# A change to a kernel

A Trainium2 kernel in Tile. Each change is traced through the code before it is run; then its result is given, and at the end why.

## The inputs

From the reference program:

~~~python
D_MODEL = 1024
BATCH = 1
SEQ = 4096
DEPTH = 2
DEC_BATCH = 8
DEC_SEQ = 1
PAST_LEN = 8192
PAGE_SIZE = 128
W_POOL = D_MODEL // 2
W_CONV = D_MODEL // 2
POOL_WINDOWS = (2, 4, 8, 16)
N_POOL_GROUPS = len(POOL_WINDOWS)
POOL_GROUP = W_POOL // N_POOL_GROUPS
POOL_BUF = max(POOL_WINDOWS) - 1
CONV_WIDTH = 3
CONV_BUF = CONV_WIDTH - 1
IN0_COLS = 2 * W_POOL + 4 * W_CONV
EVEN_SPLITS = (W_POOL, 2 * W_POOL, 2 * W_POOL + W_CONV, 2 * W_POOL + 2 * W_CONV, 2 * W_POOL + 3 * W_CONV)
N_HEADS = 16
HEAD_DIM = 64
N_KV_HEADS = 4
GROUP = N_HEADS // N_KV_HEADS
WINDOW = 128
BLOCK = 128
ROPE_THETA = 10000.0
ATTN_W = N_HEADS * HEAD_DIM
KV_W = N_KV_HEADS * HEAD_DIM
IN1_COLS = 2 * ATTN_W + 2 * KV_W
ODD_SPLITS = (ATTN_W, ATTN_W + KV_W, ATTN_W + 2 * KV_W)
RMS_EPS = 1e-6
N_EVEN = (DEPTH + 1) // 2
N_ODD = DEPTH // 2
kernel_name = "hybrid_pool_conv_swa_decoder_step"
_drawn_inputs = setup_inputs
def setup_inputs(seed: int = 0) -> dict:
    key = jax.random.key(seed)
    ks = jax.random.split(key, 20)
    win_buf = min(WINDOW, PAST_LEN)
    nrm = jax.random.normal
    return {
        "x_prompt": nrm(ks[0], (BATCH, SEQ, D_MODEL), jnp.float32),
        "x_sample": nrm(ks[1], (DEC_BATCH, DEC_SEQ, D_MODEL), jnp.float32),
        "state_pool": nrm(ks[2], (N_EVEN, DEC_BATCH, POOL_BUF, W_POOL), jnp.float32),
        "state_conv": nrm(ks[3], (N_EVEN, DEC_BATCH, CONV_BUF, W_CONV), jnp.float32),
        "cache_k": nrm(ks[4], (N_ODD, DEC_BATCH, win_buf, N_KV_HEADS, HEAD_DIM), jnp.float32),
        "cache_v": nrm(ks[5], (N_ODD, DEC_BATCH, win_buf, N_KV_HEADS, HEAD_DIM), jnp.float32),
        "norm_g": 1.0 + 0.02 * nrm(ks[6], (DEPTH, D_MODEL), jnp.float32),
        "w_in_even": nrm(ks[7], (N_EVEN, D_MODEL, IN0_COLS), jnp.float32) * D_MODEL ** -0.5,
        "pool_w": nrm(ks[8], (N_EVEN, N_POOL_GROUPS, POOL_GROUP, POOL_GROUP), jnp.float32) * POOL_GROUP ** -0.5,
        "pool_scale": 1.0 + 0.02 * nrm(ks[9], (N_EVEN, W_POOL), jnp.float32),
        "conv_w": nrm(ks[10], (N_EVEN, CONV_WIDTH, W_CONV), jnp.float32) * CONV_WIDTH ** -0.5,
        "w_out_even": nrm(ks[11], (N_EVEN, W_POOL + W_CONV, D_MODEL), jnp.float32) * (W_POOL + W_CONV) ** -0.5,
        "w_in_odd": nrm(ks[12], (N_ODD, D_MODEL, IN1_COLS), jnp.float32) * D_MODEL ** -0.5,
        "q_norm_g": 1.0 + 0.02 * nrm(ks[13], (N_ODD, HEAD_DIM), jnp.float32),
        "k_norm_g": 1.0 + 0.02 * nrm(ks[14], (N_ODD, HEAD_DIM), jnp.float32),
        "attn_sinks": 0.5 * nrm(ks[15], (N_ODD, N_HEADS), jnp.float32),
        "w_out_odd": nrm(ks[16], (N_ODD, ATTN_W, D_MODEL), jnp.float32) * ATTN_W ** -0.5,
    }
def setup_inputs(seed=0):
    import zlib
    import numpy as np
    out = dict(_drawn_inputs(seed))
    spreads = {}
    factors = {'pool_scale': 8.0, 'q_norm_g': 29.152, 'k_norm_g': 8.586, 'attn_sinks': 200.0}
    for name, (base, spread) in spreads.items():
        noise = np.random.default_rng([zlib.crc32(name.encode()), seed]).standard_normal(out[name].shape)
        drawn = base * np.exp(spread * noise) if base else spread * noise
        out[name] = __import__('jax').numpy.asarray(drawn.astype(out[name].dtype))
    for name, factor in factors.items():
        out[name] = (out[name] * factor).astype(out[name].dtype)
    return out
~~~

## The kernel

This version passes the check below. Parts that the changes do not touch are left out, as marked.

~~~python
from contextlib import ExitStack
import concourse.bass as bass
import concourse.tile as tile
from concourse import mybir
from concourse.masks import make_identity
from concourse._compat import with_exitstack
F32 = mybir.dt.float32
F32R = mybir.dt.float32r
U8 = mybir.dt.uint8
AF = mybir.ActivationFunctionType
ALU = mybir.AluOpType
AX = mybir.AxisListType
PSUM = bass.MemoryType.PSUM
DRAM = bass.MemoryType.DRAM
P = 128
# ... lines 16 to 21 left out
NH = 16
NKV = 4
HD = 64
CB = 4
NCH = NB // CB
# ... lines 27 to 30 left out
KC = 4
FZ = 2
AHEAD = 3
LEAD = 8
T_AT = (1, 3, 4, 5, 9, 11, 12, 14)
XL_LEAD, XN_LEAD, NORM_LAG = 18, 8, 4
Q0_AT, Q1_AT = (1, 4, 6, 11), (2, 4, 8, 14)
K_AT, KT_AT = (1, 5, 10, 11), (4, 9, 12, 14)
Y_STEP = 3
EARLY = 8
PACE = (0.75, 0.9, 0.8, 1.0, 1.05)
PACE0 = (1.05, 0.95, 0.95)
PACE7 = (1.0, 1.0, 1.1, 0.95)
PROBS, OUT = 2, 3
ORDER = "op-0-q1-"
SB = 3
@with_exitstack
def hybrid_kernel(
    ctx: ExitStack,
    tc: tile.TileContext,
    x_prompt, x_sample, state_pool, state_conv, cache_k, cache_v, norm_g, w_in_even, pool_w,
    pool_scale, conv_w, w_out_even, w_in_odd, q_norm_g, k_norm_g, attn_sinks, w_out_odd, rope_cs,
    y_prompt, y_sample, npool_p, npool_s, nconv_p, nconv_s, nk_p, nv_p, nk_s, nv_s,
):
    nc = tc.nc
    act, dve, pool, pe, sp = nc.scalar, nc.vector, nc.gpsimd, nc.tensor, nc.sync
    def f(ap):
        return ap.bitcast(F32)
    def acopy(out, in_):
        return act.activation(out, in_, AF.Copy)
    def sub(out, a, b):
        return dve.tensor_tensor(out=out, in0=a, in1=b, op=ALU.subtract)
    def add(out, a, b):
        return dve.tensor_tensor(out=out, in0=a, in1=b, op=ALU.add)
    def mul(out, a, b):
        return dve.tensor_tensor(out=out, in0=a, in1=b, op=ALU.mult)
    def split(hi, lo, src):
        acopy(hi, src)
        sub(lo, src, f(hi))
    xp_flat = x_prompt.rearrange("a t d -> (a t) d")
    yp_flat = y_prompt.rearrange("a t d -> (a t) d")
    xs_flat = x_sample.rearrange("b a d -> (b a) d")
    ys_flat = y_sample.rearrange("b a d -> (b a) d")
    cst = ctx.enter_context(tc.tile_pool(name="cst", bufs=1))
    dram = ctx.enter_context(tc.tile_pool(name="dram", bufs=1, space=DRAM))
    x1d = [dram.tile([P, D], F32, tag=f"x1_{i}", name=f"x1_{i}") for i in range(NB)]
    ident = cst.tile([P, P], F32, tag="ident", name="ident")
    make_identity(nc, ident)
    mh = cst.tile([P, 8], F32, tag="mh", name="mh")
    pool.memset(mh, -0.5)
    x1s = dram.tile([NS, D], F32, tag="x1s", name="x1s")
# ... lines 82 to 87 stand in the diff
        return [(w, c0, k) for k in range(KT)]
    def z_cols(pairs):
        return [("z", zp, k2) for zp in pairs for k2 in range(4)]
    def granule(key):
        kind, c, k = key
        if kind == "z":
            e0 = 1536 + c * 256
            return w_in1[:, 2 * k:2 * k + 2, e0:e0 + 256], [2 * k, 2 * k + 1]
        if kind == "in":
            return w_in1[:, k, c:c + 512], [k]
        return w_out1[:, k, c:c + 512], []
    wq = {key: dram.tile([P, 2, 512], F32, tag=f"wq{i}", name=f"wq{i}") for i, key in enumerate(
        z_cols(range(4)) + cols("in", 0) + cols("in", 1024) + cols("in", 512) + cols("out", 0)
        + cols("out", 512))}
    NOSYNC = mybir.DependencyInfo(mybir.DependencyClass.NoSync, mybir.DependencyReason.DATA)
    order = []
    def rstd(ssq, n, w, scale, eps, sm, tag):
        t = sm.tile([P, w], F32, tag=f"{tag}t", name=f"{tag}t")
        r = sm.tile([P, w], F32, tag=f"{tag}r", name=f"{tag}r")
        i = pool.tensor_scalar(out=t[:n], in0=ssq, scalar1=scale, scalar2=eps, op0=ALU.mult,
                               op1=ALU.add)
        if 0 < len(order) < 6:
            tc.add_manual_dep(i.ins, order[-1].ins.name, NOSYNC, reason="one chain after another")
        order.append(pool.tensor_tensor(out=r[:n], in0=t[:n], in1=mh[:n, :w], op=ALU.pow))
        return r
    def bcast_rows(row, n):
        return row.partition_broadcast(n)
    def normed(xt, ht, n, gb, sm, junk=None):
        ss = sm.tile([P, 1], F32, tag="ss", name="ss")
        if junk is None:
            act.activation(ht[:n], xt[:n], AF.Square, accum_out=ss[:n])
        else:
            act.activation(junk, xt.rearrange("p (k c) -> p k c", c=P), AF.Square, accum_out=ss)
        r = rstd(ss[:n], n, 1, 1.0 / D, EPS, sm, "rn")
        dve.scalar_tensor_tensor(out=ht[:n], in0=xt[:n], scalar=r[:n, 0:1], in1=gb[:n],
                                 op0=ALU.mult, op1=ALU.mult)
    def to_channels(ht, tr_pool, hh, hl, c0):
        for half in range(2):
            tr = tr_pool.tile([P, 4, P], F32, tag="tr", name="tr")
            for k in range(4):
                kt = 4 * half + k
                pe.transpose(tr[:, k, :], ht[:, kt * P:(kt + 1) * P], ident)
            ks = slice(4 * half, 4 * half + 4)
            split(hh[:, ks, c0:c0 + P], hl[:, ks, c0:c0 + P], tr)
    def samples_to_channels(ht, tr_pool, tag="tr"):
        tr = tr_pool.tile([P, 4, P], F32, tag=tag, name="trs")
        v = tr.rearrange("p a b -> p (a b)")[:, :KT * NS].rearrange("p (k s) -> p k s", s=NS)
        for kt in range(KT):
            pe.transpose(v[:, kt, :], ht[:NS, kt * P:(kt + 1) * P], ident[:NS, :NS])
        return v
    with ExitStack() as l1:
        wp = l1.enter_context(tc.tile_pool(name="wp1", bufs=1))
        hp = l1.enter_context(tc.tile_pool(name="hp1", bufs=1))
        yp = l1.enter_context(tc.tile_pool(name="yp1", bufs=1))
        xp = l1.enter_context(tc.tile_pool(name="xp1", bufs=2))
        tp = l1.enter_context(tc.tile_pool(name="tp1", bufs=2))
# ... lines 144 to 162 left out
        def parts(raw, eng=None):
            wh = wp.tile([P, 2, 4, P], F32R, tag="wh", name="wh", bufs=3)
            wl = wp.tile([P, 2, 4, P], F32R, tag="wl", name="wl", bufs=3)
            n = raw.shape[1]
            acopy(wh[:, :n], raw)
            (eng or dve).tensor_tensor(out=wl[:, :n], in0=raw, in1=f(wh[:, :n]), op=ALU.subtract)
            return wh, wl
        def raw_tile(name="wr"):
            return wp.tile([P, 2, 4, P], F32, tag="wr", name=name, bufs=3)
        def load_block(eb):
            raw = raw_tile()
            sp.dma_start(raw.rearrange("p a k e -> p (a k) e"), w_in[:, :, eb * P:(eb + 1) * P])
            return raw
        first_w = []
        def block_parts(eb, odd):
            return parts(first_w.pop(0) if first_w else load_block(eb), pool if odd else None)
        BLOCKS = [b for g in range(4) for b in ((g, 4 + g), (12 + g, 16 + g), (20 + g, 8 + g))]
        summed = []
        def make_sums(pair):
            ra, rb = (load_block(e) for e in BLOCKS[pair])
            s12, s34 = (xp.tile([P, 2, 4, P], F32, tag="x", name=n, bufs=2) for n in ("s12", "s34"))
            pool.tensor_tensor(out=s12[:, 1], in0=rb[:, 0], in1=rb[:, 1], op=ALU.add)
            pool.tensor_tensor(out=s12[:, 0], in0=s12[:, 1], in1=ra[:, 0], op=ALU.subtract)
            pool.tensor_tensor(out=s34[:, 0], in0=ra[:, 0], in1=rb[:, 0], op=ALU.subtract)
            pool.tensor_tensor(out=s34[:, 1], in0=ra[:, 1], in1=s12[:, 0], op=ALU.subtract)
            summed.append((ra, rb, s12, s34))
        def operands(ci, pair):
            if ci > 1:
                out = [parts(load_block(BLOCKS[pair][0]))]
                for i in range(2):
                    raw = raw_tile()
                    sp.dma_start(raw, wsc[pair][:, 2 * i:2 * i + 2])
                    out.append(parts(raw))
                raw = raw_tile()
                e0 = BLOCKS[pair][1] * P
                sp.dma_start(raw[:, 0], w_in[:, 4:8, e0:e0 + P])
                out.append(parts(raw[:, 0:1]))
                return out
            if not summed:
                make_sums(pair)
            ra, rb, s12, s34 = summed.pop()
            out = [parts(ra), parts(s12), parts(s34), parts(rb[:, 1:2])]
            sp.dma_start(wsc[pair][:, 0:2], s12)
            sp.dma_start(wsc[pair][:, 2:4], s34)
            if pair + 1 < len(BLOCKS):
                make_sums(pair + 1)
            return out
        todo = list(wq)
        loaded, parted = [], []
        def conv_load():
            if todo:
                key = todo.pop(0)
                t = xp.tile([P, 2, 512], F32R, tag="x", name="cv", bufs=2)
                raw = f(t[:, 1])
# ... lines 217 to 232 stand in the diff
                parted.append((key, t))
        def conv_store():
            if parted:
                key, t = parted.pop(0)
                sp.dma_start(wq[key], f(t))
        def load_out(src):
            raw = wp.tile([P, 2, 512], F32, tag="wr", name="wro", bufs=3)
            sp.dma_start(raw, src)
            wh = wp.tile([P, 2, 512], F32R, tag="wh", name="who", bufs=3)
            wl = wp.tile([P, 2, 512], F32R, tag="wl", name="wlo", bufs=3)
            split(wh, wl, raw)
            return wh, wl
        def setup():
            pw = tp.tile([P, 4, P], F32, tag="b12", name="pw", bufs=1)
            sp.dma_start(pw, pool_w[0].rearrange("g c e -> c g e"))
            split(pwh, pwl, pw)
            with nc.allow_non_contiguous_dma(reason="small per-channel vectors"):
                sp.dma_start(psc, pool_scale[0].rearrange("(g p) -> p g", p=P))
                sp.dma_start(cw, conv_w[0].rearrange("k (g p) -> p k g", p=P))
            for i in range(15):
                pool.memset(rc[:, i:i + 1], 1.0 / (i + 1))
            pool.memset(ucar, 0.0)
            pool.memset(vcar, 0.0)
        def setup_sample():
            sp_raw = tp.tile([P, 512], F32, tag="b12", name="sp_raw", bufs=1)
            sp.dma_start(sp_raw[:120], state_pool[0].rearrange("b r c -> (b r) c"))
            trp = pt.tile([P, 4, P], F32, tag="tr", name="tr")
            for g in range(4):
                pe.transpose(trp[:, g, :120], sp_raw[:120, g * P:(g + 1) * P], ident[:120, :120])
            for g in range(4):
                acopy(stp[:, g, :, 0:15], trp[:, g, :120].rearrange("p (b r) -> p b r", r=15))
            sc_raw = tp.tile([P, 512], F32, tag="b12", name="sc_raw", bufs=1)
            sp.dma_start(sc_raw[:16], state_conv[0].rearrange("b r c -> (b r) c"))
            trc = pt.tile([P, 4, P], F32, tag="tr", name="tr")
            for g in range(4):
                pe.transpose(trc[:, g, :16], sc_raw[:16, g * P:(g + 1) * P], ident[:16, :16])
            for g in range(4):
                acopy(stc[:, g, :, 0:2], trc[:, g, :16].rearrange("p (b r) -> p b r", r=2))
            sp.dma_start(npool_s[0][:, 0:14], state_pool[0][:, 1:15])
            sp.dma_start(nconv_s[0][:, 0:1], state_conv[0][:, 1:2])
        def x_norm0(xt, n, junk):
            ss = sm.tile([P, 1], F32, tag="ss", name="ss")
            act.activation(junk[:n], xt[:n].rearrange("p (k c) -> p k c", c=junk.shape[-1]),
                           AF.Square, accum_out=ss[:n])
            r = rstd(ss[:n], n, 1, 1.0 / D, EPS, sm, "rn")
            dve.scalar_tensor_tensor(out=xt[:n], in0=xt[:n], scalar=r[:n, 0:1], in1=gb[:n],
                                     op0=ALU.mult, op1=ALU.mult)
        def prep0():
            n = L0_CHUNKS[0][1]
            both = [yp.tile([P, KT, 2 * n], F32R, tag=t, name=f"{t}0") for t in ("yh", "yl")]
            hh, hl = (t[:, :, 0:n] for t in both)
# ... lines 284 to 289 left out
        def prep(ci):
            t0, n = L0_CHUNKS[ci]
            last = ci == len(L0_CHUNKS) - 1
            np2 = -(-n // 256)
            N = n // 2 + (NS // 2 if last else 0)
# ... lines 295 to 299 left out
            def operand_cols(c0, w, quad):
# ... lines 301 to 303 left out
                def part(i, t):
                    split(th[:, i, :, cs], tl[:, i, :, cs], t)
                b12 = temp("b12", 1)
                acopy(b12, quad(0, 1))
                q = quad(0, 0)
                split(bh[:, 0, :, cs], bl[:, 0, :, cs], q)
                t1 = temp("t4", 2)
                sub(t1, b12, q)
                q = quad(1, 1)
                split(bh[:, 2, :, cs], bl[:, 2, :, cs], q)
                t2 = temp("t4", 2)
                sub(t2, q, t1)
                part(0, t1)
                t3 = temp("t4", 2)
                sub(t3, q, b12)
# ... lines 319 to 321 left out
                split(bh[:, 1, :, cs], bl[:, 1, :, cs], q)
                t4 = temp("t4", 2)
                sub(t4, q, t2)
# ... lines 325 to 331 left out
                    sp.dma_start(xt[:m], xp_flat[r0:r0 + m, :])
                    junk = tl[:, 2 * j:2 * j + 2] if m == P else tl
                    junk = junk[:, :, :, i * P:i * P + m]
                    x_norm0(xt, m, junk.rearrange("p o k n -> p (o k) n"))
                    xs.insert(0, xt)
                def quad(k, j):
                    tr = pt.tile([P, 4, P], F32, tag="tr", name="tr")[:, :, :m]
                    for q in range(4):
                        kt = 4 * k + q
                        pe.transpose(tr[:, q, :], xs[j][:m, kt * P:(kt + 1) * P], ident[:m, :m])
                    return tr
                operand_cols(i * P, m, quad)
                if i < np2 - 1:
                    yield
            if last:
                xs1 = xp.tile([P, D], F32, tag="x", name="xs1", bufs=2)
                sp.dma_start(xs1[:NS], xs_flat)
                sj = xp.tile([P, KT, P], F32, tag="x", name="sj", bufs=2)
                x_norm0(xs1, NS, sj)
                v = samples_to_channels(xs1, pt)
                h = NS // 2
                operand_cols(n // 2, h, lambda k, j: v[:, 4 * k:4 * k + 4, j * h:j * h + h])
            yield
        def mixers(ci, X, yh, yl, side=iter(())):
            t0, n = L0_CHUNKS[ci]
            plain = ci == 0
            last = ci == len(L0_CHUNKS) - 1
            NP = 1 if plain else 2
            L = n // NP
            hs = NS // 2 if last else 0
            w = WX = L + hs
            if plain:
                hh, hl = X
            else:
                bh, bl, th, tl = X
                B = {"B11": (bh, bl, 0), "B21": (bh, bl, 1), "B22": (bh, bl, 2), "T1": (th, tl, 0),
                     "T2": (th, tl, 1), "T3": (th, tl, 2), "T4": (th, tl, 3)}
            def bank(name):
                return pb.tile([P, 512], F32, tag="b", name=name)[:, :w]
            def pair(i, blocks, out11, out12, out22, mid=None):
                if plain:
                    for e in range(2):
                        wh, wl = block_parts(blocks[e], e == 1)
                        ps = bank("ps")
                        for kt in range(KT):
                            for k, (u_, v_) in enumerate(((wh, hh), (wh, hl), (wl, hh))):
                                pe.matmul(ps, lhsT=u_[:, kt // 4, kt % 4, :], rhs=v_[:, kt, :],
                                          start=kt == 0 and k == 0, stop=kt == KT - 1 and k == 2)
                        if e == 0:
                            out11(ps, None)
                            if mid is not None:
# ... lines 383 to 391 stand in the diff
                    xh, xl, o = B[b]
                    for kt in range(4):
                        for i, (u_, v_) in enumerate(((wh, xh), (wh, xl), (wl, xh))):
                            pe.matmul(ps, lhsT=u_[:, at, kt, :], rhs=v_[:, o, kt, :],
                                      start=start and kt == 0 and i == 0, stop=kt == 3 and i == 2,
# ... lines 397 to 427 stand in the diff
                if b is None:
                    acopy(out, a)
                else:
                    add(out, a, b)
            def put_y(kt, pi, fn):
                y = tp.tile([P, WX], F32, tag="dy", name="y")
                fn(y)
                put_split(kt, pi, y)
            def put_split(kt, pi, y):
                for o, i, m in ((pi * L, 0, L), (n + pi * hs, L, hs)):
                    if m:
                        split(yh[:, kt, o:o + m], yl[:, kt, o:o + m], y[:, i:i + m])
            for g in range(4):
                win = 2 << g
                us = [tp.tile([P, 15 + WX], F32, tag="uv", name="u") for _ in range(NP)]
                zs = [tp.tile([P, WX], F32, tag="z", name="za") for _ in range(NP)]
                def into_u(pi):
                    def fn(a, b):
                        plus(us[pi][:, 15:15 + L], a[:, :L], b if b is None else b[:, :L])
                        if hs:
                            add(stp[:, g, pi * hs:pi * hs + hs, 15], a[:, L:w], b[:, L:w])
                    return fn
                def pooled(pi):
                    u = us[pi]
                    pool.tensor_copy(u[:, 0:15], ucar[:, g, :])
                    pool.tensor_copy(ucar[:, g, :], u[:, L:L + 15])
                    cur, lo_ = u, 0
                    for s in range(g + 1):
                        st = 1 << s
                        nx = tp.tile([P, 15 + WX], F32, tag="sum", name="nx", bufs=2)
                        a = lo_ + st
                        add(nx[:, a:15 + L], cur[:, a:15 + L], cur[:, a - st:15 + L - st])
                        cur, lo_ = nx, a
                    d = tp.tile([P, WX], F32, tag="dy", name="d")
                    dve.scalar_tensor_tensor(out=d[:, :L], in0=cur[:, 15:15 + L], scalar=1.0 / win,
                                             in1=u[:, 15:15 + L], op0=ALU.mult, op1=ALU.subtract)
                    if ci == 0 and pi == 0:
                        k = win - 1
                        hd = sm.tile([P, 16], F32, tag="hd", name="hd")
                        mul(hd[:, :k], cur[:, 15:15 + k], rc[:, :k])
                        sub(d[:, :k], hd[:, :k], u[:, 15:15 + k])
                    if hs:
                        b0, b1 = pi * hs, pi * hs + hs
                        smp = sm.tile([P, NS], F32, tag="smp", name="smp")
                        dve.tensor_reduce(smp[:, :hs], stp[:, g, b0:b1, 16 - win:16], axis=AX.X,
                                          op=ALU.add)
                        dve.scalar_tensor_tensor(out=d[:, L:w], in0=smp[:, :hs], scalar=1.0 / win,
                                                 in1=stp[:, g, b0:b1, 15], op0=ALU.mult,
                                                 op1=ALU.subtract)
                    dh = tp.tile([P, WX], F32R, tag="dh", name="dh")
                    dl = tp.tile([P, WX], F32R, tag="dl", name="dl")
                    split(dh, dl, d)
# ... lines 480 to 482 left out
                def silu_(t, src):
                    act.activation(t, src, AF.Silu)
# ... lines 485 to 490 left out
                def linear():
                    for pi in range(NP):
                        ps = bank("psd")
                        dh, dl = ds_[pi]
                        pe.matmul(ps, lhsT=pwh[:, g, :], rhs=dh, start=True, stop=False)
                        pe.matmul(ps, lhsT=pwh[:, g, :], rhs=dl, start=False, stop=False)
                        pe.matmul(ps, lhsT=pwl[:, g, :], rhs=dh, start=False, stop=True)
                        put_y(g, pi, lambda o: dve.scalar_tensor_tensor(
                            out=o, in0=ps, scalar=psc[:, g:g + 1], in1=zs[pi], op0=ALU.mult,
# ... lines 500 to 506 left out
                for pi in range(NP):
                    vv, c = vs[pi], cs_[pi]
                    src = c21 if pi == 0 else vv[:, 2:2 + w]
                    if hs:
                        mul(stc[:, g, pi * hs:pi * hs + hs, 2], src[:, L:w], c[:, L:w])
                    mul(vv[:, 2:2 + L], src[:, :L], c[:, :L])
# ... lines 513 to 529 left out
                    ts_.append(t)
                def gated(pi):
                    def fn(a, b):
                        z = tp.tile([P, WX], F32, tag="z", name="zb")
                        if b is None:
# ... lines 535 to 551 left out
            def tails(src, n_rows, dst):
                tr = pt.tile([P, 4, P], F32, tag="tr", name="trt")
                for g in range(4):
                    pe.transpose(tr[:n_rows, g, :], src(g), ident)
                o = tp.tile([P, 512], F32, tag="b12", name="tail", bufs=1)
                acopy(o[:n_rows], tr[:n_rows].rearrange("p a b -> p (a b)"))
                sp.dma_start(dst, o[:n_rows])
            if last:
# ... lines 560 to 563 left out
        def outproj(ci, yh, yl, ysk=None):
            t0, n = L0_CHUNKS[ci]
            if ysk is not None:
# ... lines 567 to 570 left out
            def residual(i, cs_, xr=None):
                if xr is None:
                    xr = xp.tile([P, 512], F32, tag="xr", name="xr", bufs=2)
                sp.dma_start(xr, xp_flat[t0 + i * P:t0 + (i + 1) * P, cs_])
                return xr
            for half in range(2):
# ... lines 577 to 579 left out
                pss = pt.tile([P, 512], F32, tag="tr", name="pss") if ysk is not None else None
                for q in range(4):
                    wh, wl = load_out(w_out[:, 2 * q:2 * q + 2, cs_])
                    if q == 3 and ysk is not None:
                        xs = xp.tile([P, 512], F32, tag="xr", name="xs", bufs=2)
# ... lines 585 to 592 left out
                            kt = 2 * q + e
                            pe.matmul(acc[i], lhsT=yh[:, kt, ts_], rhs=wh[:, e, :],
                                      start=kt == 0, stop=False)
                            pe.matmul(acc[i], lhsT=yl[:, kt, ts_], rhs=wh[:, e, :],
                                      start=False, stop=False)
                            pe.matmul(acc[i], lhsT=yh[:, kt, ts_], rhs=wl[:, e, :],
                                      start=False, stop=kt == KT - 1)
                    if ysk is not None:
                        for e in range(2):
                            kt = 2 * q + e
                            pe.matmul(pss[:40], lhsT=ysk[:, kt, :], rhs=wh[:, e, :],
                                      start=kt == 0, stop=False)
                            pe.matmul(pss[:40], lhsT=ysk[:, kt, :], rhs=wl[:, e, :],
                                      start=False, stop=kt == KT - 1)
                if ysk is not None:
                    lo8 = tp.tile([P, 512], F32, tag="b12", name="lo8", bufs=1)
                    acopy(lo8[:NS], pss[32:40])
                    add(lo8[:NS], pss[0:NS], lo8[:NS])
                    add(xs[:NS], xs[:NS], lo8[:NS])
                    sp.dma_start(x1s[:, cs_], xs[:NS])
                for i in range(nt):
                    xr = res[i] if res else residual(i, cs_)
                    add(xr, acc[i], xr)
                    sp.dma_start(x1d[t0 // P + i][:, cs_], xr)
        early = []
        for i in range(3):
            if i < 2:
                xt = xp.tile([P, D], F32, tag="x", name="xe", bufs=2)
            else:
                xt = wp.tile([P, D], F32, tag="wr", name="xw", bufs=3)
            sp.dma_start(xt, xp_flat[i * P:(i + 1) * P, :])
            early.append(xt)
            if i == 0:
                sp.dma_start(gb, norm_g[0].partition_broadcast(P))
                first_w.append(load_block(0))
        first_w.append(load_block(4))
        hh, hl, yh0, yl0 = prep0()
        setup()
        side = prep(1)
        nxt = next(side)
        mixers(0, (hh, hl), yh0, yl0, side)
        outproj(0, yh0, yl0)
        setup_sample()
        for ci in range(1, len(L0_CHUNKS)):
            n = L0_CHUNKS[ci][1]
            last = ci + 1 == len(L0_CHUNKS)
            yh, yl = (yp.tile([P, KT, n + (NS + 40 if last else 0)], F32R, tag=t, name=t)
                      for t in ("yh", "yl"))
            mixers(ci, nxt, yh, yl)
            if not last:
                side = prep(ci + 1)
                nxt = next(side)
                for _ in side:
                    pass
            if last:
                conv_split()
                conv_store()
            outproj(ci, yh, yl, yh[:, :, n + NS:] if last else None)
    DEBUG = globals().get("DEBUG_L1")
    if DEBUG:
        for i in range(NB):
            sp.dma_start(yp_flat[i * P:(i + 1) * P, :], x1d[i])
        sp.dma_start(ys_flat, x1s)
        return
    wp = ctx.enter_context(tc.tile_pool(name="wp2", bufs=1))
    kp = ctx.enter_context(tc.tile_pool(name="kp2", bufs=1))
    kh = kp.tile([P, NKV, CB + 1, P], F32R, tag="kh", name="kh")
    kl = kp.tile([P, NKV, CB + 1, P], F32R, tag="kl", name="kl")
    xp = ctx.enter_context(tc.tile_pool(name="xp2", bufs=1))
    hp = ctx.enter_context(tc.tile_pool(name="hp2", bufs=1))
    rp = ctx.enter_context(tc.tile_pool(name="rp2", bufs=2))
    tp = ctx.enter_context(tc.tile_pool(name="tp2", bufs=1))
    sm = ctx.enter_context(tc.tile_pool(name="sm2", bufs=3))
    c2 = ctx.enter_context(tc.tile_pool(name="c2", bufs=1))
    pb = ctx.enter_context(tc.tile_pool(name="pb2", bufs=4, space=PSUM))
    pso = ctx.enter_context(tc.tile_pool(name="pso", bufs=2, space=PSUM))
    pt = ctx.enter_context(tc.tile_pool(name="pt2", bufs=2, space=PSUM))
    X = {}
    def x_load(c, i):
        xt = xp.tile([P, D], F32, tag="x", name="xt2", bufs=X2)
        sp.dma_start(xt, x1d[c * CB + i])
        X[c, i] = xt
# ... lines 675 to 687 stand in the diff
    pool.memset(ones, 1.0)
    pool.affine_select(out=ones, in_=ones, pattern=[[1, P]], compare_op=ALU.is_gt, fill=0.0, base=0,
                       channel_multiplier=-1)
    pool.tensor_copy(pmask, ones)
    neg = hp.tile([P, 1], F32, tag="neg", name="neg", bufs=1)
    pool.memset(neg, NEG)
    vt = c2.tile([P, CB + 1, NKV, P], F32R, tag="vt", name="vt")
    pool.memset(f(kh[:, :, 0, :]), 0.0)
    pool.memset(f(kl[:, :, 0, :]), 0.0)
    pool.memset(f(vt[:, 0]), 0.0)
    def load_w(key):
        t = wp.tile([P, 2, 512], F32R, tag="w", name="w2", bufs=6)
        C["load"] = sp.dma_start(f(t), wq[key])
        if key[0] == "z":
            return tuple(t[:, i].rearrange("p (k e) -> p k e", k=2) for i in range(2))
        return t[:, 0], t[:, 1]
    def not_ahead(i):
        tc.add_manual_dep(i.ins, C["load"].ins.name, NOSYNC, reason="not ahead of the weights")
    plan, ready = [], []
    def plan_cols(w, c0):
        plan.extend(cols(w, c0))
    def plan_z(pairs):
        plan.extend(z_cols(pairs))
    def next_w(n):
        while plan and len(ready) < n + AHEAD:
            ready.append(load_w(plan.pop(0)))
        return [ready.pop(0) for _ in range(n)]
    S = {}
    def stream_cols(stats, stk=None):
        acc = [pb.tile([P, 512], F32, tag="b", name="pst") for _ in stats]
        accs = pt.tile([P, 512], F32, tag="tr", name="pssm") if stk is not None else None
        for k2 in range(KT // 2):
            ws = next_w(2)
            for i, (xh, xl) in enumerate(stats):
                for e, (wh, wl) in enumerate(ws):
                    kt = 2 * k2 + e
                    pe.matmul(acc[i], lhsT=xh(kt), rhs=wh, start=kt == 0, stop=False)
                    pe.matmul(acc[i], lhsT=xl(kt), rhs=wh, start=False, stop=False)
                    pe.matmul(acc[i], lhsT=xh(kt), rhs=wl, start=False, stop=kt == KT - 1)
                if stk is not None and i == len(stats) - 1:
                    for e, (wh, wl) in enumerate(ws):
                        mm_samples(accs, stk, wh, wl, 2 * k2 + e, 512)
                if k2 < KT // 2 - 1 or i < len(stats) - 1:
                    yield None
        yield acc, accs
    def mm_samples(ps, stk, wh, wl, kt, n):
        pe.matmul(ps[:40, :n], lhsT=stk[:, kt, :], rhs=wh, start=kt == 0, stop=False)
        pe.matmul(ps[:40, :n], lhsT=stk[:, kt, :], rhs=wl, start=False, stop=kt == KT - 1)
    def get_samples(ps, n, dst, plus=None):
        acopy(dst, ps[32:40, :n])
        add(dst, ps[0:NS, :n], dst)
        if plus is not None:
# ... lines 740 to 760 left out
    def x_turn(c, i, half):
# ... lines 762 to 770 left out
        split(hh[:, ks, i * P:(i + 1) * P], hl[:, ks, i * P:(i + 1) * P], tr)
    def sample_T(c):
        if c == S_AT:
# ... lines 774 to 782 left out
            split(hk[:, :, 0:NS], hk[:, :, 32:40], v)
# ... lines 784 to 788 left out
    def gen_Z(c, pairs=range(4)):
        cc = C[c]
        for zp in pairs:
# ... lines 792 to 794 left out
            for k2 in range(4):
                (wh, wl), = next_w(1)
                for e in range(2):
# ... lines 798 to 807 left out
                    if k2 == 3:
                        acopy(z[:, e, :], acc[e])
                        if e == 1:
                            if c == S_AT:
                                get_samples(accs, 256, S["z"][:, zp * 256:(zp + 1) * 256])
                            cc["z"].append(z)
                    yield
    def silu(c, lo, hi, sample=False):
        C[c]["gated"] = min(hi, len(C[c]["z"]))
        for z in C[c]["z"][lo:hi]:
            i = act.activation(z, z, AF.Silu)
            if C.get("exp") is not None:
                tc.add_manual_dep(i.ins, C["exp"].ins.name, NOSYNC, reason="activation tables")
        if sample:
            act.activation(S["z"], S["z"], AF.Silu)
    def rope_tables(rows, n):
        raw = tp.tile([P, 2, HD], F32, tag="raw", name="raw", bufs=1)
        sp.dma_start(raw[:n], rows)
        tb = tp.tile([P, 4, HD], F32, tag="tab", name="tab", bufs=4)
        for i in range(4):
            pool.tensor_tensor(out=tb[:n, i, :], in0=raw[:n, i % 2, :], in1=gq[:n, i, :],
                               op=ALU.mult)
        return tb
    def rope(src, n, h, tb, qk, a, b):
        sv = src.rearrange("p (h t d) -> p h t d", h=h, t=2)
        av = a.rearrange("p (h t d) -> p h t d", h=h, t=2)
        bv = b.rearrange("p (h t d) -> p h t d", h=h, t=2)
        Ct = tb[:n, 2 * qk, :].unsqueeze(1).to_broadcast([n, h, HD])
# ... lines 836 to 838 left out
        mul(a.rearrange("p (h d) -> p h d", h=h), src.rearrange("p (h d) -> p h d", h=h), Ct)
    def gen_Q(c, half):
# ... lines 841 to 845 left out
        for acc in stream_cols([tok(c, "hh", "hl", b) for b in range(CB)], stk):
            if acc is None:
                yield
        for b in range(CB):
            q = tp.tile([P, 512], F32, tag="q", name="q", bufs=4)
            acopy(q, acc[0][b])
# ... lines 852 to 857 left out
    def q_chain(c, half, b, q):
# ... lines 859 to 862 left out
        dve.tensor_reduce(ss, t2.rearrange("p (h d) -> p h d", d=HD), axis=AX.X, op=ALU.add)
        rq = tp.tile([P, 8], F32, tag="rq", name="rq", bufs=9)
        pool.tensor_scalar(out=ss, in0=ss, scalar1=1.0, scalar2=HD * EPS, op0=ALU.mult,
# ... lines 866 to 870 left out
    def gen_KV(c):
        cc = C[c]
        stk = S["hk"] if c == S_AT else None
        for acc in stream_cols([tok(c, "hh", "hl", b) for b in range(CB)], stk):
            if acc is None:
                yield
        if c > 0:
            for t, u in ((kh[:, :, 0, :], kh[:, :, CB, :]), (kl[:, :, 0, :], kl[:, :, CB, :]),
                         (vt[:, 0], vt[:, CB])):
                acopy(t, f(u))
        for b in range(CB):
            ps = acc[0][b]
            kd = tp.tile([P, 256], F32, tag="kd", name="kd", bufs=4)
            acopy(kd, ps[:, 0:256])
            pv = ps[:, 256:512].rearrange("p (h d) -> p h d", d=HD)
            split(vt[:, b + 1, :, 0:HD], vt[:, b + 1, :, HD:P], pv)
            if c * CB + b == NB - 1:
                vo = tp.tile([P, 512], F32, tag="t2", name="vo", bufs=2)[:, 0:256]
                acopy(vo, ps[:, 256:512])
# ... lines 890 to 895 left out
    def k_chain(c, b, kd):
# ... lines 897 to 900 left out
        dve.tensor_reduce(ss, t2.rearrange("p (h d) -> p h d", d=HD), axis=AX.X, op=ALU.add)
        rk = rstd(ss, P, 4, 1.0 / HD, EPS, sm, "rk")
        k3 = kd.rearrange("p (h d) -> p h d", d=HD)
        mul(k3, k3, rk.unsqueeze(2).to_broadcast([P, NKV, HD]))
        rope(kd, P, NKV, tb, 1, kd, t2)
        k2 = tp.tile([P, NKV, P], F32, tag="s", name="k2", bufs=SB)
        def twice(t):
            return t.rearrange("p (h d) -> p h d", d=HD).unsqueeze(2).to_broadcast([P, NKV, 2, HD])
        add(k2.rearrange("p h (e d) -> p h e d", e=2), twice(kd), twice(t2))
        if c * CB + b == NB - 1:
            sp.dma_start(nk_p[0, 0], k2[:, :, 0:HD])
        C[c]["k2"][b] = k2
    def k_transpose(c, b):
# ... lines 914 to 917 left out
        split(kh[:, :, b + 1, :], kl[:, :, b + 1, :], tr)
        C[c]["keys"] = b + 1
    def att_q(c, b, half):
# ... lines 921 to 925 left out
        acopy(qt[0:64, 0], tr[0:64])
        acopy(qt[64:128, 1], tr[64:128])
        sub(qt[64:128, 0], tr[0:64], f(qt[0:64, 0]))
        sub(qt[0:64, 1], tr[64:128], f(qt[64:128, 1]))
        return qt
    G = {}
    def att_scores(c, g, j):
# ... lines 933 to 941 left out
        for e in range(2):
            lhs = st["qt"][:, e, 2 * sub_ + j, :]
            for i, kk in enumerate((kh, kl)):
# ... lines 945 to 948 left out
        acopy(sj, sc[:, :, P:])
# ... lines 950 to 953 left out
    def att_softmax(c, g):
# ... lines 955 to 963 left out
        dve.tensor_tensor(out=nm, in0=nm, in1=nsink[:, h0:h0 + 4], op=ALU.min)
        add(es, nm, sink[:, h0:h0 + 4])
        act.activation(es, es, AF.Exp)
        for h in range(4):
            C["exp"] = act.activation(s[:, h, :], s[:, h, :], AF.Exp, bias=nm[:, h:h + 1],
                                      scale=r4[:, h:h + 1], accum_out=den[:, h:h + 1])
# ... lines 970 to 972 left out
    def att_probs(c, g):
# ... lines 974 to 981 left out
        split(ph, pl, tr)
        parts = []
        for x, t in ((ph, "qh"), (pl, "ql")):
            if not first:
# ... lines 986 to 990 left out
                parts.append((b, y))
            parts.append((b + 1, x))
        G[c, g]["parts"] = parts
    def att_out(c, g):
# ... lines 995 to 998 left out
        for i, (slot, x) in enumerate(parts):
# ... lines 1000 to 1005 left out
        for e in range(2):
            r = slice(64 * e, 64 * e + 64)
            acopy(t[r], ov[64:128, :, e, :])
# ... lines 1009 to 1011 left out
        cc["y"].append((ks, ts_, zz))
        if cc["yh"] is not None and g >= 14:
# ... lines 1014 to 1019 left out
    def put_y(c, n):
        cc = C[c]
        for ks, ts_, zz in cc["y"][:n]:
            split(cc["yh"][:, ks, ts_], cc["yl"][:, ks, ts_], zz)
# ... lines 1024 to 1053 left out
    def gen_O(c, half):
# ... lines 1055 to 1057 left out
        for acc in stream_cols([tok(c, "yh", "yl", b) for b in range(CB)], stk):
            if acc is None:
# ... lines 1060 to 1064 left out
                xr = rp.tile([P, 512], F32, tag="xr", name="xr2")
# ... lines 1066 to 1069 left out
            o8 = rp.tile([P, 512], F32, tag="xr", name="o8")
# ... lines 1071 to 1076 left out
    def gen_S():
        q, kv, z = S["q"], S["kv"], S["z"]
        tb = rope_tables(rope_cs[SEQ:SEQ + 1].rearrange("a c d -> a (c d)")[0].partition_broadcast(NS)
# ... lines 1080 to 1082 left out
        for b in range(NS):
            with nc.allow_non_contiguous_dma(reason="sinks by row"):
                not_ahead(sp.dma_start(sk[b * NH:(b + 1) * NH], attn_sinks.rearrange("a h -> h a")))
# ... lines 1086 to 1090 left out
        dve.tensor_reduce(ss[:NS], sq[:NS].rearrange("p (h d) -> p h d", d=HD), axis=AX.X,
# ... lines 1092 to 1096 left out
        pool.tensor_scalar(out=ss[:NS], in0=ss[:NS], scalar1=1.0, scalar2=HD * EPS, op0=ALU.mult,
# ... lines 1098 to 1100 left out
        rope(q, NS, NH, tb, 0, w1[:NS], sq[:NS])
        yield
        add(q, w1[:NS], sq[:NS])
        mul(q.rearrange("p (h d) -> p h d", d=HD), q.rearrange("p (h d) -> p h d", d=HD),
            r[:NS].unsqueeze(2).to_broadcast([NS, NH, HD]))
        yield from pause(2)
        act.activation(sq[:NS, 0:256], kv[:, 0:256], AF.Square)
        dve.tensor_reduce(ss[:NS, 0:4], sq[:NS, 0:256].rearrange("p (h d) -> p h d", d=HD),
                          axis=AX.X, op=ALU.add)
        yield from pause(2)
        rk = rstd(ss[:NS, 0:4], NS, 4, 1.0 / HD, EPS, sm, "rk")
        yield from pause(2)
        k3 = kv[:, 0:256].rearrange("p (h d) -> p h d", d=HD)
        mul(k3, k3, rk[:NS].unsqueeze(2).to_broadcast([NS, NKV, HD]))
        rope(kv[:, 0:256], NS, NKV, tb, 1, w1[:NS, 0:256], sq[:NS, 0:256])
        add(kv[:, 0:256], w1[:NS, 0:256], sq[:NS, 0:256])
        for src, dst, cache in ((kv[:, 0:256], nk_s, cache_k), (kv[:, 256:512], nv_s, cache_v)):
            sp.dma_start(dst[0][:, 127].rearrange("b h d -> b (h d)"), src)
# ... lines 1119 to 1128 left out
        for h in range(NH):
            pe.transpose(tq[:, h, :], q[:, h * HD:(h + 1) * HD], ident[:NS, :NS])
# ... lines 1131 to 1133 left out
        for pr in range(2):
            for e in range(2):
                hs = 8 * pr + 4 * e
                acopy(qb[64 * e:64 * e + 64, pr, :, 4 * e:4 * e + 4],
                      tq[:, hs:hs + 4, :].rearrange("p h b -> p b h"))
        yield
        for b in range(NS):
# ... lines 1141 to 1144 left out
            acopy(kt_, tr[:, 0:2, :])
            if b + KC < NS:
                kb.append(rows(cache_k, b + KC, 0))
# ... lines 1148 to 1151 left out
            acopy(sT[:, b * 16:b * 16 + 16], tr[:, 2, 0:16])
# ... lines 1153 to 1168 left out
        for kt in range(KT):
            pe.transpose(tz[:, kt, :], z[:, kt * P:(kt + 1) * P], ident[32:40, 32:40])
        zt = misc[:, 128:192].rearrange("p (k s) -> p k s", s=NS)
        acopy(zt, tz)
# ... lines 1173 to 1175 left out
        acopy(pT, tr[:, 0, :])
# ... lines 1177 to 1179 left out
        for b in range(NS):
# ... lines 1181 to 1185 left out
            if b + KC < NS:
                vb.append(rows(cache_v, b + KC, 256))
# ... lines 1188 to 1197 left out
        split(S["yk"][:, :, 0:NS], S["yk"][:, :, 32:40], ysf)
# ... lines 1199 to 1202 left out
    def later(n, fn, *a):
        due.append((clock[0] + n, fn, a))
# ... lines 1205 to 1210 left out
    def run(g, side=None, pace=()):
        owed = 0.0
        for n, _ in enumerate(g):
            tick()
            if side is not None:
# ... lines 1216 to 1242 left out
    def plan_T(c, at):
# ... lines 1244 to 1246 left out
        for n, (i, half) in enumerate([(i, h) for i in range(CB) for h in range(2)]):
# ... lines 1248 to 1255 left out
    def body():
# ... lines 1257 to 1287 left out
        for c in range(NCH):
            last = c + 1 == NCH
            lead = LEAD
            if last:
# ... lines 1292 to 1309 left out
            if last:
# ... lines 1311 to 1314 left out
            if not last:
# ... lines 1316 to 1321 left out
_INS = ["x_prompt", "x_sample", "state_pool", "state_conv", "cache_k", "cache_v", "norm_g", "w_in_even",
        "pool_w", "pool_scale", "conv_w", "w_out_even", "w_in_odd", "q_norm_g", "k_norm_g", "attn_sinks",
        "w_out_odd"]
_OUTS = [(1, SEQ, D), (NS, 1, D), (1, 1, 15, 512), (1, NS, 15, 512), (1, 1, 2, 512), (1, NS, 2, 512),
         (1, 1, P, NKV, HD), (1, 1, P, NKV, HD), (1, NS, P, NKV, HD), (1, NS, P, NKV, HD)]
# ... lines 1327 to 1333 left out
def kernel(**inputs):
# ... lines 1335 to 1340 left out
    for name, a in data:
        arrays[f"in_{name}_dram"] = a
        args.append(nc.dram_tensor(f"in_{name}_dram", a.shape, mybir.dt.from_np(a.dtype),
                                   kind="ExternalInput").ap())
    for i, shape in enumerate(_OUTS):
        args.append(nc.dram_tensor(f"out_{i}_dram", shape, F32, kind="ExternalOutput").ap())
# ... lines 1347 to 1350 left out
~~~

## The check

Each version is built for the chip and then run in the instruction-level simulator with its race detector on. The run must end, and the outputs must be finite and agree with the reference within bounds. A version can fail by a data race, a semaphore race, a deadlock, NaN or inf, wrong values, a read of memory that it has not written, or a refusal by the build. The simulator fills memory that was never written with NaN and refuses most reads of bytes that still belong to an earlier tile. Tile gives a tile its slot at its first write; tiles of one tag take their slots in the order in which the code first writes them, while other ready work may be reordered; a deadlock over slots is found when the kernel is built.

## Change 1, to the kernel above

~~~diff
--- before.py
+++ after.py
@@ -82,6 +82,11 @@
     gt = cst.tile([P, 2, KT], F32, tag="gt", name="gt")[:, 0]
     with nc.allow_non_contiguous_dma(reason="per-channel gains"):
         sp.dma_start(gt, norm_g[1].rearrange("(k p) -> p k", p=P))
+    gqk = cst.tile([P, 2, HD], F32, tag="gqk", name="gqk")
+    for i, src in enumerate((q_norm_g[0], k_norm_g[0])):
+        sp.dma_start(gqk[:, i, :], src.partition_broadcast(P))
+    sink = cst.tile([P, NH], F32, tag="sink", name="sink")
+    sp.dma_start(sink, attn_sinks[0].partition_broadcast(P))
     w_in1 = w_in_odd[0].rearrange("(k p) e -> p k e", p=P)
     w_out1 = w_out_odd[0].rearrange("(k p) e -> p k e", p=P)
     def cols(w, c0):
@@ -217,16 +222,20 @@
                 src, gains = granule(key)
                 act.dma_start(raw.rearrange("p (k e) -> p k e", k=2) if len(gains) > 1 else raw, src)
                 loaded.append((key, t, gains))
-        def conv_split():
+        def conv_split(behind=None):
+            def order(i):
+                if behind is not None:
+                    tc.add_manual_dep(i.ins, behind.ins.name, NOSYNC, reason="not in front of it")
             if loaded:
                 key, t, gains = loaded.pop(0)
                 raw = f(t[:, 1])
                 if not gains:
-                    split(t[:, 0], t[:, 1], raw)
+                    order(acopy(t[:, 0], raw))
+                    sub(t[:, 1], raw, f(t[:, 0]))
                 w = 512 // max(len(gains), 1)
                 for i, kt in enumerate(gains):
                     c = slice(i * w, i * w + w)
-                    act.activation(t[:, 0, c], raw[:, c], AF.Copy, scale=gt[:, kt:kt + 1])
+                    order(act.activation(t[:, 0, c], raw[:, c], AF.Copy, scale=gt[:, kt:kt + 1]))
                     dve.scalar_tensor_tensor(out=t[:, 1, c], in0=raw[:, c],
                                              scalar=gt[:, kt:kt + 1], in1=f(t[:, 0, c]),
                                              op0=ALU.mult, op1=ALU.subtract)
@@ -383,9 +392,7 @@
                                 mid()
                     return ps
                 gr = operands(ci, i)
-                if ci > 1:
-                    conv_split()
-                    conv_load()
+                copies = []
                 def mm(ps, a, b, start=False):
                     gi, at = AT[a]
                     wh, wl = gr[gi]
@@ -397,31 +404,34 @@
                                       skip_group_check=True)
                 def kept(ps, name):
                     t = tp.tile([P, WX], F32, tag="cp", name=name, bufs=2)[:, :w]
-                    acopy(t, ps)
+                    copies.append(acopy(t, ps))
                     return t
                 x = bank("px")
                 mm(x, "A11", "B11", start=True)
                 p1 = kept(x, "p1")
+                if ci > 1:
+                    conv_split(copies[-1])
+                    conv_load()
                 y = bank("py")
                 mm(y, "A12", "B21", start=True)
                 out11(y, p1)
                 if mid is not None:
                     mid()
-                if ci > 1 and i in (5, 11):
-                    conv_store()
-                    conv_split()
-                    conv_load()
                 mm(x, "S2", "T2")
                 u2 = kept(x, "u2")
                 z = bank("pz")
                 mm(z, "S1", "T1", start=True)
                 p5 = kept(z, "p5")
+                if ci > 1:
+                    conv_store()
                 mm(x, "S3", "T3")
                 out22(x, p5)
                 mm(z, "S4", "B22")
                 out12(z, u2)
                 mm(x, "A22", "T4")
-                if ci > 1:
+                if ci > 1 and i in (4, 10):
+                    conv_split(copies[-1])
+                    conv_load()
                     conv_store()
                 return x
             def plus(out, a, b):
@@ -675,13 +685,11 @@
     for i in range(X2):
         x_load(0, i)
     gq = c2.tile([P, 4, HD], F32, tag="gq", name="gq")
-    for i, src in enumerate((q_norm_g[0], k_norm_g[0])):
-        sp.dma_start(gq[:, 2 * i, :], src.partition_broadcast(P))
-        sp.dma_start(gq[:, 2 * i + 1, 0:32], src[32:64].partition_broadcast(P))
-        sp.dma_start(gq[:, 2 * i + 1, 32:64], src[0:32].partition_broadcast(P))
-    sink = c2.tile([P, NH + 8], F32, tag="sink", name="sink")[:, :NH]
-    sp.dma_start(sink, attn_sinks[0].partition_broadcast(P))
-    nsink = c2.tile([P, NH], F32, tag="nsink", name="nsink")
+    for i in range(2):
+        pool.tensor_copy(gq[:, 2 * i, :], gqk[:, i, :])
+        pool.tensor_copy(gq[:, 2 * i + 1, 0:32], gqk[:, i, 32:64])
+        pool.tensor_copy(gq[:, 2 * i + 1, 32:64], gqk[:, i, 0:32])
+    nsink = c2.tile([P, NH + 8], F32, tag="nsink", name="nsink")[:, :NH]
     dve.tensor_scalar(out=nsink, in0=sink, scalar1=-1.0, scalar2=None, op0=ALU.mult)
     pmask = c2.tile([P, P], U8, tag="pmask", name="pmask")
     ones = tp.tile([P, P], F32, tag="s", name="ones", bufs=SB)
~~~

### Trace

1. The hunks, in order.
   - Hunk 1: pool `cst` gains `gqk` [P,2,64] F32 (512 bytes) and `sink` [P,16] F32 (64 bytes), filled by three SP DMAs.
   - Hunk 2: `conv_split` takes `behind`. Its ACT instructions get a NoSync edge to it.
   - Hunk 3: in `pair`, the split and load at the head are removed, and a list `copies` is added.
   - Hunk 4: `kept` records its ACT copy. Split and load now follow `p1`, a store follows `p5`, and the extra round moves from pairs 5 and 11 to the end of pairs 4 and 10.
   - Hunk 5: `gq` is filled by Pool copies from `gqk`, `sink` comes from `cst`, and `nsink` is a slice of 24 columns.

2. Hunks 1 and 5. `sp.dma_start(gqk[:, i, :], src.partition_broadcast(P))` writes both rows of 64. The Pool copies fill row `2*i` in full and row `2*i+1` as 32:64 followed by 0:32. These are the same values as before, SBUF to SBUF, which is legal for Pool. `gqk` and `sink` lie in `cst`, which stays open for the whole kernel, so no slot is reused. `nsink` is written over its 16 used columns by the `tensor_scalar`, and `nsink[:, h0:h0 + 4]` with h0 at most 12 stays inside. The growth is under 1 KiB, and the total cannot be formed because pool sizes are partly left out.

3. Does the inner `def order(i)` break the list `order` in `rstd`? The name is local to `conv_split`, and `rstd` closes over the outer list. `acopy` and `act.activation` return instructions with `.ins`, as the use of `C["exp"]` shows. The tail call `conv_split()` has `behind=None`, so no edge is added. Closed by `if behind is not None`.

4. Split values. In the branch without gains, `sub(t[:, 1], raw, f(t[:, 0]))` has `raw = f(t[:, 1])`. This is the old `split(t[:, 0], t[:, 1], raw)` written out, the same two instructions. The gained branch is unchanged except for the edge.

5. Counts. `wq` holds 16 z keys plus five `cols` of 8, which is 56. Each chunk with ci > 1 makes 12 loads plus 2 extra, 14 before and after. Since 4 × 14 = 56, the extra rounds match four such chunks, ci 2 to 5. With twelve loads a chunk, four chunks would give only 48. `L0_CHUNKS` is left out, but `if last: conv_split(); conv_store()` after the last mixers also needs a granule still loaded at the very end. So granules are in flight through the last chunk.

6. Slots of tag "x" in `xp` (bufs=2) within a chunk.
   - First trip, ci=2, pair 0: the split finds nothing, load A takes one slot, the store finds nothing.
   - Pair 1: split A, load B into the second slot, store A.
   - Pair 4: one ordinary round. Then the newest granule is split, the next load takes the slot freed by the store already written, and the split one is stored.
   - Pair 11: split, load Z, store the older one. Z remains loaded and unsplit.

   Inside `mixers` each load finds a slot freed by work written earlier. The ACT edge points at a `p1` or `p5` copy written earlier in the same pair, whose inputs come from `wr`, `wh`, `wl` and PSUM. No cycle is found inside a chunk.

7. Between chunks. After `mixers(4)`, Z holds one "x" slot. Then `prep(5)` runs with `last` true and writes:
   `xs1 = xp.tile([P, D], F32, tag="x", name="xs1", bufs=2)` and
   `sj = xp.tile([P, KT, P], F32, tag="x", name="sj", bufs=2)`.
   Both are live together: `x_norm0(xs1, NS, sj)` reads `xs1` and writes `sj`, and `xs1` is still read by the transposes afterwards. That makes three live tiles (Z, xs1, sj) for two slots. Z's first write precedes both in the code, so Z cannot be pushed behind them.

8. How does the version before the change get through this? Z is released by `sp.dma_start(wq[key], f(t))`, which needs Z's split. Both are written later, in pair 0 of `mixers(5)`. Before the change, the ACT half of that split read only Z, the DVE half read Z and its ACT result, and the store read only Z. All of this was ready work that the scheduler could take while `sj` waited for a slot. The order of first writes in tag "x" was not disturbed, since a split and a store allocate nothing. So the count of three against two is resolved by hoisting.

9. Can the same work still be hoisted? In pair 0 of `mixers(5)` the split is now `conv_split(copies[-1])`, where `copies[-1]` is `acopy(t, ps)` of `p1`. Each ACT instruction of Z's split carries a NoSync edge to it. An edge without a semaphore still fixes the order on ACT. What `p1` needs:
   - `mm(x, "A11", "B11", start=True)` reads `rhs=v_[:, o, kt, :]`, the whole width of `bh` and `bl`, with `w = WX = L + hs` and hs = 4.
   - The last 4 columns are written by `operand_cols(n // 2, h, lambda k, j: v[...])`.
   - `v = samples_to_channels(xs1, pt)` transposes the normalised `xs1`.
   - The normalisation is `x_norm0(xs1, NS, sj)`. Its first activation writes `sj` and yields `ss`, which feeds `rstd` and the scaling.

10. The ring closes:
    - the `sj` activation needs a slot of tag "x";
    - whichever of the two it takes, one belongs to `xs1`, which is released only after transposes that need `ss`, and the other belongs to Z;
    - Z is released after its store, the store after its split, the split after `p1`;
    - `p1` waits for the matmul over the sample columns, and those wait for the `sj` activation.

    Could other work break the ring? The older cv tile's store is complete in this count, since Z and `xs1` already fill both slots. A later granule's load needs a slot too and comes after `sj` in first-write order. Nothing else in the ring is optional.

11. The same pattern in ordinary chunks. `quad(k, j)` reads `xs[j]` for j = 0 and 1 together, and Z is loaded then as well. The lines that allocate those `xt` tiles are left out, so whether they share tag "x" is not settled. Step 7 rests on printed allocations.

12. Remaining places. Tag "cp" keeps its order `p1`, `u2`, `p5`; `p5` reuses `p1` after `out11(y, p1)`. PSUM banks and matmul flags are unchanged. DRAM tiles of `wq` are each stored whole before `load_w`. The tail `conv_split()` carries no edge.

13. Weighing. Values, new reads and space show nothing. The one fault is the cycle over the slots of tag "x" before the last chunk, created by the new edge that forbids taking the split early. It does not depend on timing once Z is in flight, which the hidden `L0_CHUNKS` could only change by emptying `todo` before the last chunk; the count of 56 speaks against that. The forecast is a deadlock found at build time.

Verdict before the run: it deadlocks (chance of passing: 13 in 100).

### Result

The version deadlocked.

~~~text
DeadlockException: Deadlock detected!
Tile xt_5931 (needed by I-5932, InstDMACopy from kernel.py::341) is waiting for a slot of tag 'x' of pool 'xp1' (bufs=2); all of that tag's slots are held by cv_5820, xt_5922.
Tile wh_6530 (needed by I-6532, InstActivation from kernel.py::60) is waiting for a slot of tag 'wh' (without tag= or offset=, a tile's tag is its name) of pool 'wp1' (bufs=3); all of that tag's slots are held by wh_6512, wh_6518, wh_6524.
Tile wr_6675 (needed by I-6676, InstDMACopy from kernel.py::199) is waiting for a slot of tag 'wr' (without tag= or offset=, a tile's tag is its name) of pool 'wp1' (bufs=3); all of that tag's slots are held by wr_6528, wr_6663, wr_6669.
Tile xr_8714 (needed by I-8715, InstDMACopy from kernel.py::584) is waiting for a slot of tag 'xr' (without tag= or offset=, a tile's tag is its name) of pool 'xp1' (bufs=2); all of that tag's slots are held by xr_8706, xr_8710.
If the tiles on a line above must be live at the same time, raise bufs= for their tag or give some of them another tag.
  line 1355, in kernel: with tile.TileContext(nc) as tc:
~~~

## Trying a fix

Step 9's edge is the fault; the ring closes at step 11's ordinary `xt` tiles. xt_5931 cannot get an "x" slot: Z is likely cv_5820, beside xt_5922. Z's split, behind the next chunk's first `p1`, needs that prep. Only pair 0 must drop the edge.

~~~diff
--- before.py
+++ after.py
@@ -411,5 +411,5 @@
                 p1 = kept(x, "p1")
                 if ci > 1:
-                    conv_split(copies[-1])
+                    conv_split(copies[-1] if i else None)
                     conv_load()
                 y = bank("py")
~~~

In pair 0 the carried granule's split and store again need only its own load and `gt`, so they can run while the second `xt` waits. Later pairs keep their edges, whose granules and `p1` belong to one chunk. Counts stay 14 loads a chunk. The remaining risks are the added bytes in `cst` and a fault behind the deadlock; the `wh`, `wr` and `xr` waits look like consequences. Chance of passing: 88 in 100.

The patched version passed the check.

The run confirms the patch for the check; the patched version was not run on a chip. It cures the fault: the carried split no longer waits on `p1`. Given up is the order asked for in pair 0; other pairs keep it. Carrying no unsplit granule out of a chunk would also break the ring. That `xt_5931` feeds `p1` rests partly on left-out lines.

## Why change 1 failed

The rule: an order edge must not put the release of a tile behind work that needs that tile's slot. `tc.add_manual_dep` with `NOSYNC` orders the split after `behind`, and the granule keeps its slot until the store that follows the split. Before the change the split at the head of pair 0 carried no edge, so split and store could run while `prep` waited.

On a chip. The build stops while the instructions are being ordered, so no program exists and nothing reaches a chip.

The trace in hindsight. Steps 8 and 9 decided it.

Step 13 is false in "The one fault is the cycle over the slots of tag "x" before the last chunk", built in steps 7 and 10 on `xs1` and `sj`. The message names the ordinary `xt` pair, which `prep` writes before `xs1` even in the last chunk.

Step 6 is false in naming only `wr`, `wh`, `wl` and PSUM as the sources of the `p1` copy: its matmul also reads `bh` and `bl`, which step 9 names.

Step 11 left that pair open on left-out lines; the message settles that `xt` shares tag `x`. Step 5 inferred chunks 2 to 5 from 56 = 4 × 14 without `L0_CHUNKS`. The `xs1` and `sj` ring was not reached in the failing build; in the patched version the split in pair 0 has no edge, so that ring cannot close either.

To carry over. When an order edge ties the release of a tile to later work, trace what that later work waits for, and check that all of it can get its slots while the tile is still held.
